# A change to a kernel

A Trainium2 kernel in Tile for eight cores. Each change is traced through the code before it is run; then its result is given, and at the end why.

## The reference

~~~python
import jax, jax.numpy as jnp
from jax import lax
import numpy as np
D_MODEL = 1024
BATCH = 1
SEQ = 1024
DEPTH = 1
D_MIX = D_MODEL
D_CONV = D_MIX // 2
N_CONV_HEADS = 8
CONV_WIDTH = 31
D_POOL = D_MIX - D_CONV
POOL_WINDOWS = (2, 4, 8, 16)
N_POOL_GROUPS = len(POOL_WINDOWS)
POOL_GROUP_DIM = D_POOL // N_POOL_GROUPS
D_IN = 2 * D_CONV + D_POOL
D_FF = 2816
FFN_CONV_WIDTH = 3
EPS = 1e-6
kernel_name = "hybrid_conformer_pool_convffn_block"
def _rmsnorm(x, g):
    xf = x.astype(jnp.float32)
    y = xf * lax.rsqrt(jnp.mean(xf * xf, axis=-1, keepdims=True) + EPS)
    return (y * g.astype(jnp.float32)).astype(x.dtype)
def _layernorm(x, g, b):
    xf = x.astype(jnp.float32)
    mu = jnp.mean(xf, axis=-1, keepdims=True)
    xc = xf - mu
    var = jnp.mean(xc * xc, axis=-1, keepdims=True)
    y = xc * lax.rsqrt(var + EPS) * g.astype(jnp.float32) + b.astype(jnp.float32)
    return y.astype(x.dtype)
def _causal_dwconv(x, w, b):
    k, c = w.shape
    y = lax.conv_general_dilated(
        x, w[:, None, :].astype(x.dtype), window_strides=(1,),
        padding=((k - 1, 0),), dimension_numbers=("NWC", "WIO", "NWC"),
        feature_group_count=c)
    return y + b
def _conformer_conv_mixer(a_val, a_gate, conv_w, conv_b, ln_g, ln_b):
    h = a_val * jax.nn.sigmoid(a_gate)
    h = _causal_dwconv(h, conv_w, conv_b)
    h = _layernorm(h, ln_g, ln_b)
    return jax.nn.silu(h)
def _multiscale_pool_mixer(xb, pool_w, pool_scale):
    bsz, s, _ = xb.shape
    xg = xb.reshape(bsz, s, N_POOL_GROUPS, POOL_GROUP_DIM).astype(jnp.float32)
    cs = jnp.cumsum(xg, axis=1)
    pos = jnp.arange(1, s + 1, dtype=jnp.float32)
    outs = []
    for gi, w in enumerate(POOL_WINDOWS):
        c = cs[:, :, gi]
        lag = jnp.pad(c[:, : s - w], ((0, 0), (w, 0), (0, 0)))
        cnt = jnp.minimum(pos, float(w))[None, :, None]
        outs.append((c - lag) / cnt - xg[:, :, gi])
    d = jnp.stack(outs, axis=2).astype(xb.dtype)
    y = jnp.einsum("bsgc,gcd->bsgd", d, pool_w).reshape(bsz, s, D_POOL)
    return y * pool_scale
def setup_float32(seed: int = 0) -> dict:
    key = jax.random.key(0)
    ks = jax.random.split(key, 17)
    f32 = jnp.float32
    L = DEPTH
    def nrm(k, shape, scale):
        return jax.random.normal(k, shape, f32) * scale
    return {
        "x": jax.random.normal(ks[0], (BATCH, SEQ, D_MODEL), f32),
        "norm_mix_g": 1.0 + nrm(ks[1], (L, D_MODEL), 0.05),
        "w_in": nrm(ks[2], (L, D_MODEL, D_IN), D_MODEL ** -0.5),
        "conv_a_w": nrm(ks[3], (L, CONV_WIDTH, D_CONV), CONV_WIDTH ** -0.5),
        "conv_a_b": nrm(ks[4], (L, D_CONV), 0.02),
        "ln_a_g": 1.0 + nrm(ks[5], (L, D_CONV), 0.05),
        "ln_a_b": nrm(ks[6], (L, D_CONV), 0.02),
        "pool_w": nrm(ks[7], (L, N_POOL_GROUPS, POOL_GROUP_DIM, POOL_GROUP_DIM), POOL_GROUP_DIM ** -0.5),
        "pool_scale": 1.0 + nrm(ks[8], (L, D_POOL), 0.1),
        "w_out": nrm(ks[9], (L, D_MIX, D_MODEL), D_MIX ** -0.5),
        "norm_ffn_g": 1.0 + nrm(ks[10], (L, D_MODEL), 0.05),
        "w_up": nrm(ks[11], (L, D_MODEL, 2 * D_FF), D_MODEL ** -0.5),
        "conv_f_w": nrm(ks[12], (L, FFN_CONV_WIDTH, D_FF), FFN_CONV_WIDTH ** -0.5),
        "conv_f_b": nrm(ks[13], (L, D_FF), 0.02),
        "w_down": nrm(ks[14], (L, D_FF, D_MODEL), D_FF ** -0.5),
        "norm_final_g": 1.0 + nrm(ks[15], (D_MODEL,), 0.05),
    }
def reference_float32(x, norm_mix_g, w_in, conv_a_w, conv_a_b, ln_a_g, ln_a_b, pool_w,
              pool_scale, w_out, norm_ffn_g, w_up, conv_f_w, conv_f_b, w_down,
              norm_final_g):
    for l in range(DEPTH):
        h = _rmsnorm(x, norm_mix_g[l])
        proj = h @ w_in[l]
        a_val, a_gate, b_in = jnp.split(proj, [D_CONV, 2 * D_CONV], axis=-1)
        ya = _conformer_conv_mixer(a_val, a_gate, conv_a_w[l], conv_a_b[l],
                                   ln_a_g[l], ln_a_b[l])
        yb = _multiscale_pool_mixer(b_in, pool_w[l], pool_scale[l])
        x = x + jnp.concatenate([ya, yb], axis=-1) @ w_out[l]
        h = _rmsnorm(x, norm_ffn_g[l])
        gate, val = jnp.split(h @ w_up[l], 2, axis=-1)
        gate = _causal_dwconv(gate, conv_f_w[l], conv_f_b[l])
        x = x + (jax.nn.silu(gate) * val) @ w_down[l]
    return _rmsnorm(x, norm_final_g)
_drawn_inputs = setup_float32
def setup_float32(seed=0):
    import zlib
    import numpy as np
    out = dict(_drawn_inputs(seed))
    spreads = {}
    factors = {'conv_a_b': 3.925, 'ln_a_b': 7.258, 'conv_f_b': 6.64}
    for name, (base, spread) in spreads.items():
        noise = np.random.default_rng([zlib.crc32(name.encode()), seed]).standard_normal(out[name].shape)
        drawn = base * np.exp(spread * noise) if base else spread * noise
        out[name] = __import__('jax').numpy.asarray(drawn.astype(out[name].dtype))
    for name, factor in factors.items():
        out[name] = (out[name] * factor).astype(out[name].dtype)
    return out
def setup_inputs():
    return {k: jnp.asarray(v).astype(jnp.bfloat16) for k, v in setup_float32(0).items()}
def reference(**inputs):
    out = reference_float32(**{k: v.astype(jnp.float32) for k, v in inputs.items()})
    return jax.tree.map(lambda v: v.astype(jnp.bfloat16), out)
~~~

## The kernel

This version passes the check below. Parts that the changes do not touch are left out, as marked.

~~~python
import ml_dtypes
import numpy as np
from concourse import mybir, bass
from concourse.masks import make_identity
from concourse.replica_groups import get_cc_xor_peer_info
BF = mybir.dt.bfloat16
F32 = mybir.dt.float32
ACT = mybir.ActivationFunctionType
ALU = mybir.AluOpType
ET = mybir.EngineType
EPS = 1e-6
WINDOWS = (2, 4, 8, 16)
FFH = 1408
NT = 11
TABW = 2 * 288
# ... lines 16 to 25 left out
def _table():
    t = np.zeros((8, 128, TABW), np.float32)
    for r in range(8):
        first = r < 2
        for gs in range(2):
            w = WINDOWS[2 * (r % 2) + gs]
            base = 288 * gs
            for o in range(-2, 256):
# ... lines 34 to 36 left out
                for s in range(o - w + 1, o + 1):
# ... lines 38 to 43 left out
                    elif s < 128:
# ... lines 45 to 54 left out
def kernel(tc, ins, outs):
    nc = tc.nc
    PE = nc.tensor
    V = nc.vector
    A = nc.scalar
    G = nc.gpsimd
    SP = nc.sync
    tab_d = nc.inline_tensor(_table(), name="postab")
    msk_d = nc.inline_tensor(_masks(), name="posmask")
    with (
        tc.tile_pool(name="sb", bufs=1) as sb,
        tc.tile_pool(name="ps", bufs=1, space=bass.MemoryType.PSUM) as ps,
        tc.manual_schedule(engines={ET.PE, ET.DVE, ET.Activation, ET.Pool, ET.SP}),
    ):
        def bank(i, shape, dt=F32, name=None):
            return ps.tile(shape, dt, tag=f"b{i}", name=name or f"bk{i}")
        def peer(arm, x):
            p = get_cc_xor_peer_info(arm.logical, x, node_id_4=arm.node_id_4)
            return dict(pid=p.peer_pid, routing_id=p.peer_routing_id, dma_engine_mask=p.peer_dma_mask)
        def rows(nm):
            return ins[nm][0].rearrange("(k p) -> k p", p=128)
        def after(dma, inst):
            tc.add_manual_dep(dma.ins, inst.ins.name, mybir.DependencyInfo(mybir.DependencyClass.Sync, mybir.DependencyReason.DATA), reason="load pacing")
        def mm(out, lhsT, rhs, start, stop):
            return PE.matmul(out, lhsT, rhs, start=start, stop=stop, skip_group_check=True)
        def scaled(eng, out, in_, col):
            if eng is A:
                return A.activation(out, in_, ACT.Copy, scale=col)
            return eng.tensor_scalar(out=out, in0=in_, scalar1=col, scalar2=None, op0=ALU.mult)
        ident = sb.tile([128, 128], BF, name="ident")
        make_identity(nc, ident[:])
# ... lines 86 to 88 left out
        A.dma_start(out=vt0[:], in_=rows("norm_mix_g"))
        A.dma_start(out=vt2[:], in_=ins["conv_a_w"][0].rearrange("k (c p) -> (k c) p", p=128))
        A.preload_act_table_set("silu_and_others")
        small = [(0, "norm_ffn_g", 8), (8, "conv_a_b", 2), (10, "pool_scale", 2), (12, "ln_a_g", 4), (16, "ln_a_b", 4), (20, "conv_f_b", 11)]
        for r0, nm, n in small:
            G.dma_start(out=vt1[r0:r0 + n, :], in_=rows(nm))
        G.dma_start(out=vt1[31:64, :], in_=ins["conv_f_w"][0].rearrange("k (c p) -> (k c) p", p=128))
        pid = SP.partition_id()
        xp = sb.tile([128, 2, 1024], BF, name="xp")
        xh = sb.tile([32, 1024], BF, name="xh")
        SP.dma_start(out=xp[:, 0, :], in_=ins["x"][0, bass.ds((pid // 2) * 256, 128), :])
        SP.dma_start(out=xp[:, 1, :], in_=ins["x"][0, bass.ds((pid // 2) * 256 + 128, 128), :])
        SP.dma_start(out=xh[:], in_=ins["x"][0, bass.ds((((pid // 2) + 3) % 4) * 256 + 224, 32), :])
        xhq = sb.tile([128, 256], BF, name="xhq")
        SP.dma_start(out=xhq[:], in_=ins["x"][0, bass.ds((((pid // 2) + 3) % 4) * 256 + 224, 32), :].rearrange("t (q c) -> (t q) c", q=4))
        tabm = sb.tile([128, 2], F32, name="tabm")
        w_in = sb.tile([128, 8, 3, 256], BF, name="w_in", tag="wbig")
        wi = ins["w_in"][0].rearrange("(k p) n -> p k n", p=128)
        hs = pid % 2
        for j, c in ((0, 512), (1, 0), (2, 1024)):
            for k in (0, 4):
                SP.dma_start(out=w_in[:, k:k + 4, j, :], in_=wi[:, k:k + 4, bass.ds(hs * 256 + c, 256)])
            if j == 0:
                SP.dma_start(out=tabm[:], in_=msk_d[bass.ds(pid * 128, 128), :])
        tab = sb.tile([128, TABW], BF, name="tab")
        SP.dma_start(out=tab[:], in_=tab_d[bass.ds(pid * 128, 128), :])
        pw = sb.tile([128, 2, 128], BF, name="pw")
        SP.dma_start(out=pw[:], in_=ins["pool_w"][0].rearrange("g c d -> c g d"))
        xo = sb.tile([128, 1024], BF, name="xo")
        xo2 = sb.tile([2, 1024], BF, name="xo2")
        SP.dma_start(out=xo[:], in_=ins["x"][0, bass.ds(pid * 128, 128), :])
        SP.dma_start(out=xo2[:], in_=ins["x"][0, bass.ds(((pid + 7) % 8) * 128 + 126, 2), :])
        w_out = sb.tile([128, 8, 1024], BF, name="w_out", tag="wout")
        wo = ins["w_out"][0].rearrange("(k p) n -> p k n", p=128)
        SP.dma_start(out=w_out[:, 4:6, :], in_=wo[:, bass.ds(hs * 2 + 4, 2), :])
        SP.dma_start(out=w_out[:, 6:8, :], in_=wo[:, bass.ds(6 - hs * 2, 2), :])
        SP.dma_start(out=w_out[:, 0:2, :], in_=wo[:, bass.ds(hs * 2, 2), :])
        SP.dma_start(out=w_out[:, 2:4, :], in_=wo[:, bass.ds(2 - hs * 2, 2), :])
        half = pid // 4
        wu = ins["w_up"][0].rearrange("(k p) n -> p k n", p=128)
        wg = sb.tile([128, 8, FFH], BF, name="wg")
# ... lines 130 to 136 stand in the diff
                if only is None or q == only:
# ... lines 138 to 145 stand in the diff
        vp = V.partition_id()
        hv, hgv = vp % 2, vp // 4
        ha = A.partition_id() % 2
        o512 = sb.tile([128, 128], BF, name="o512")
        V.memset(o512[:], 1.0 / 512)
        o1024 = sb.tile([128, 1], BF, name="o1024")
        V.memset(o1024[:], 1.0 / 1024)
        onesf = sb.tile([128, 128], F32, name="onesf")
        V.memset(onesf[:], 1.0)
        mhalf = sb.tile([128, 3], F32, name="mhalf")
        V.memset(mhalf[:], -0.5)
# ... lines 157 to 164 stand in the diff
        T4 = sb.tile([128, 4, 32], F32, name="T4")
        E4 = sb.tile([128, 32], F32, name="E4")
        V.tensor_reduce(out=E4[:], in_=ident[:].rearrange("p (t q) -> p t q", q=4), axis=mybir.AxisListType.X, op=ALU.add)
        V.tensor_copy(T4[:], E4[:].unsqueeze(1).broadcast_to([128, 4, 32]))
        x1z = sb.tile([128, 8, 2, 128], BF, name="x1z")
        V.memset(x1z[:], 0.0)
        yr = sb.tile([128, 4, 130], BF, name="yr")
# ... lines 172 to 181 stand in the diff
                for _ in range(n):
                    PE.matmul(t[:], wz[:, 0:128], wz[:], start=True, stop=True)
            warm(7, 4, "warm0")
            gmp = bank(4, [128, 8], BF, "gmp")
            PE.transpose(gmp[:], vt0[:], ident[0:8, 0:8])
            warm(6, 1, "warm0b")
            gm = sb.tile([128, 8], F32, name="gm")
            V.tensor_copy(gm[:], gmp[:])
            wps = bank(3, [128, 4, 62], F32, "wps")
            for s in range(4):
                for j in range(4):
                    mm(wps[32 * s:32 * s + 32, j, :], vt2[:, 32 * j:32 * j + 32], ident[0:62, 0:62], j == 0, True)
            for s in range(4):
                q0 = 1 if s == 3 else 0
                k0 = 23 - 8 * s + q0
                A.activation(Wp[32 * s:32 * s + 32, :, :, q0:8].rearrange("p j c q -> p j q c"),
                             wps[32 * s:32 * s + 32, :, 2 * k0:2 * (k0 + 8 - q0)].rearrange("p j (q c) -> p j q c", c=2), ACT.Copy, scale=0.5)
            S = sb.tile([128, 4, 16, 32], BF, name="S")
            def build(j):
                G.tensor_tensor(
                    out=S[:, j, :, :], in0=eye4[:].unsqueeze(1).broadcast_to([128, 16, 32]),
                    in1=Wp[:, j, :, :].rearrange("p c q -> p (c q)").unsqueeze(2).broadcast_to([128, 16, 32]), op=ALU.mult)
            warm(7, 1, "warm1")
            pt = [bank(i, [128, 3, 288], BF, f"pt{i}") for i in range(3)]
            for c0, cn, src in ((32, 128, xp[:, 0, :]), (160, 128, xp[:, 1, :]), (0, 32, xh[:])):
                for k in range(8):
                    PE.transpose(pt[k // 3][:, k % 3, c0:c0 + cn], src[:, k * 128:k * 128 + 128], ident[0:cn, 0:cn])
            warm(7, 1, "warm2")
            junk = sb.tile([128, 1024], BF, name="junk")
            ss = sb.tile([128, 3], F32, name="ss")
            for b in range(2):
                A.activation(junk[:], xp[:, b, :], ACT.Square, scale=1.0 / 32, accum_out=ss[:, b:b + 1])
            ssq = sb.tile([128, 1], F32, name="ssq")
            A.activation(junk[:, 0:256], xhq[:], ACT.Square, scale=1.0 / 32, accum_out=ssq[:])
            build(0)
            build(1)
            ms = sb.tile([128, 3], F32, name="ms")
            rs = sb.tile([128, 3], F32, name="rs")
            hT = sb.tile([128, 8, 288], BF, name="hT")
            ig = [bank(4 + m, [128, 288], F32, f"ig{m}") for m in range(2)]
            iv = [bank(6 + m, [128, 288], F32, f"iv{m}") for m in range(2)]
            ssp = bank(3, [128, 1], F32, "ssp")
            for k in range(8):
                scaled(V, hT[:, k, :], pt[k // 3][:, k % 3, :], gm[:, k:k + 1])
                for m in range(2):
                    mm(ig[m][:], w_in[:, k, 0, m * 128:m * 128 + 128], hT[:, k, :], k == 0, k == 7)
                if k == 1:
                    mm(ssp[:], T4[:].rearrange("p q c -> p (q c)"), ssq[:], True, True)
                if k == 4:
                    V.tensor_scalar(out=ms[:, 0:2], in0=ss[:, 0:2], scalar1=EPS, scalar2=None, op0=ALU.add)
                    V.tensor_scalar(out=ms[:, 2:3], in0=ssp[:], scalar1=EPS, scalar2=None, op0=ALU.add)
                    G.tensor_tensor(out=rs[:], in0=ms[:], in1=mhalf[:], op=ALU.pow)
            build(2)
            build(3)
            hg = G.partition_id() // 4
            dgx = sb.tile([128, 288], F32, name="dgx")
            V.tensor_scalar(out=dgx[:, 32:160], in0=ident[:], scalar1=rs[:, 0:1], scalar2=None, op0=ALU.mult)
            V.tensor_scalar(out=dgx[:, 160:288], in0=ident[:], scalar1=rs[:, 1:2], scalar2=None, op0=ALU.mult)
            V.tensor_scalar(out=dgx[0:32, 0:32], in0=ident[0:32, 0:32], scalar1=rs[0:32, 2:3], scalar2=tabm[0:32, 0:1], op0=ALU.mult, op1=ALU.mult)
            def val(m):
                for k in range(8):
                    mm(iv[m][:], w_in[:, k, 1, m * 128:m * 128 + 128], hT[:, k, :], k == 0, k == 7)
            pvp = bank(2, [128, 64], BF, "pvp")
            PE.transpose(pvp[:], vt1[:], ident[0:64, 0:64])
            pv = sb.tile([128, 64], F32, name="pv")
            V.tensor_copy(pv[:], pvp[:])
            gf = pv[:, 0:8]
            cab, psc = pv[:, 8:10], pv[:, 10:12]
            cfb, cfw = pv[:, 20:31], pv[:, 31:64]
            gfb = sb.tile([128, 5, 130], BF, name="gfb")
            G.tensor_copy(gfb[:], gf[:, 3:8].unsqueeze(2).broadcast_to([128, 5, 130]))
            rb = bank(3, [128, 288], F32, "rb")
            mm(rb[:, 32:288], onesf[:], dgx[:, 32:288], True, False)
            mm(rb[:, 0:32], onesf[0:32, :], dgx[0:32, 0:32], False, True)
            rbs = sb.tile([128, 288], F32, name="rbs")
# ... lines 257 to 263 stand in the diff
                V.tensor_tensor(out=gn[:, m, :], in0=ig[m][:], in1=rbs[:], op=ALU.mult)
# ... lines 265 to 299 stand in the diff
                for q in range(8):
# ... lines 301 to 351 stand in the diff
                return yo[:, c, :] if c < 2 else yr[:, c - 2, :]
            def stats(cts, first):
                for b, c0 in ((0, 0), (1, 2)):
                    for i in range(2):
                        for c in cts:
                            t = yq[:, c, :] if i else yc(c)
                            mm(st[:, 2 * i + b:2 * i + b + 1], t[:, c0:c0 + 128], o512[:, 0:1], first, c == 3)
# ... lines 359 to 388 stand in the diff
                A.activation(ym[:, c, :], z[:, c, :], ACT.Silu, bias=lnb[:, c:c + 1], scale=lng[:, c:c + 1])
            for c in range(4):
                proj(c, ym[:, c, :], c == 3)
            x1b = sb.tile([128, 8, 130], BF, name="x1b")
            for m in range(3):
                scaled(A, h2[:, 0, m, :], pxs(m), gf[:, m:m + 1])
            V.tensor_tensor(out=h2[:, 0, 3:6, :], in0=px[1][:], in1=gfb[:, 0:3, :], op=ALU.mult)
            sent = V.tensor_tensor(out=h2[:, 0, 6:8, :], in0=px[2][:, 0:2, :], in1=gfb[:, 3:5, :], op=ALU.mult)
            load_up(4, 2, sent, only=1)
            for arm in tc.SwitchCoreId([ET.Pool], n=128):
                cc.remote_dma(h2[:, 1, :, :], h2[:, 0, :, :], remote_sem=cc.sems[2], **peer(arm, 4))
            cc.wait_inc(cc.sems[2], 8, acquire=[h2[:, 1, :, :]])
            sq = sb.tile([128, 8, 130], BF, name="sq")
            A.copy(x1b[:, 0:3, :], px[0][:])
            V.tensor_copy(x1b[:, 3:6, :], px[1][:])
            V.tensor_copy(x1b[:, 6:8, :], px[2][:, 0:2, :])
            A.activation(sq[:, 0:3, :], x1b[:, 0:3, :], ACT.Square)
            A.activation(sq[:, 3:8, :], x1b[:, 3:8, :], ACT.Square)
            aT = sb.tile([128, NT, 2, 128], BF, name="aT")
            pgs, pls = {}, {}
            def up(i, o):
                for k in range(8):
                    mm(pgs[i][:, o, :], wg[:, k, i * 128:i * 128 + 128], h2[:, o, k, :], k == 0 and o.start == 0, k == 7)
                for k in range(8):
                    mm(pls[i][:, o, :], wv[:, k, i * 128:i * 128 + 128], h2[:, o, k, 2:130], k == 0 and o.start == 0, k == 7)
            def up_banks(i):
                bg, bl = (0, 1) if i == 2 else (4 + (i + (i > 2)) % 2, 6 + (i + (i > 2)) % 2)
                pgs[i] = bank(bg, [128, 2, 130], F32, f"pg{i}")
                pls[i] = bank(bl, [128, 2, 128], F32, f"pl{i}")
            for i in range(3):
                up_banks(i)
            up(0, slice(0, 1))
            up(1, slice(0, 1))
            st2 = bank(3, [128, 2], F32, "st2")
            for m in range(8):
                for b, c0 in ((0, 0), (1, 2)):
                    mm(st2[:, b:b + 1], sq[:, m, c0:c0 + 128], o1024[:], m == 0 and b == 0, m == 7)
            v2 = sb.tile([128, 2], F32, name="v2")
            V.tensor_scalar(out=v2[:], in0=st2[:], scalar1=EPS, scalar2=None, op0=ALU.add)
            r2 = sb.tile([128, 2], F32, name="r2")
            G.tensor_tensor(out=r2[:], in0=v2[:], in1=mhalf[:, 0:2], op=ALU.pow)
            dg2 = sb.tile([128, 130], F32, name="dg2")
# ... lines 431 to 455 stand in the diff
                b, c, w = pieces[n]
                pd[n] = bank((0, 1, 2, 3, 4)[n], [128, w], F32, f"pd{n}")
                for m in range(w // 128):
                    mm(pd[n][:, m * 128:m * 128 + 128], x1z[:, c // 128 + m, b, :], ident[:], m == 0, False)
            T = {}
            def tiles(i):
                T[i] = dict(
                    gs=sb.tile([128, 2, 130], F32, name=f"gs_{i}", tag="gs", bufs=3),
                    t0=sb.tile([128, 2, 128], F32, name=f"t0_{i}", tag="t0", bufs=3),
                    t1=sb.tile([128, 2, 128], F32, name=f"t1_{i}", tag="t1", bufs=2),
                    sg=sb.tile([128, 2, 128], BF, name=f"sg_{i}", tag="sg", bufs=2),
                    vb=sb.tile([128, 2, 128], BF, name=f"vb_{i}", tag="vb", bufs=3))
            def value(i):
                A.copy(T[i]["vb"][:], pls[i][:])
            def gate(i):
                gs, t0 = T[i]["gs"], T[i]["t0"]
                V.tensor_tensor(out=gs[:], in0=pgs[i][:], in1=rbF[:], op=ALU.mult)
                scaled(A, t0[:], gs[:, :, 0:128], cfw[:, i:i + 1])
            def taps(i):
                gs, t0, t1, sg, vb = (T[i][n] for n in ("gs", "t0", "t1", "sg", "vb"))
                V.scalar_tensor_tensor(out=t1[:], in0=gs[:, :, 1:129], scalar=cfw[:, 11 + i:12 + i], in1=t0[:], op0=ALU.mult, op1=ALU.add)
                V.scalar_tensor_tensor(out=t1[:], in0=gs[:, :, 2:130], scalar=cfw[:, 22 + i:23 + i], in1=t1[:], op0=ALU.mult, op1=ALU.add)
                A.activation(sg[:], t1[:], ACT.Silu, bias=cfb[:, i:i + 1])
                last = i == NT - 1
                eng, h = (V, hgv) if last else (G, hg)
                for o, c in ((0, h * 64), (1, 64 - h * 64)):
                    src = pls[i][:, o, :] if last else vb[:, o, :]
                    eng.tensor_tensor(out=aT[:, i, :, bass.ds(c, 64)], in0=sg[:, o, :].rearrange("p (b t) -> p b t", b=2),
# ... lines 484 to 594 stand in the diff
~~~

## The check

Each version is built for the chip and then run in the instruction-level simulator with its race detector on. The run must end, and the outputs must be finite and agree with the reference within bounds. A version can fail by a data race, a semaphore race, a deadlock, NaN or inf, wrong values, a read of memory that it has not written, or a refusal by the build. The simulator fills memory that was never written with NaN and refuses most reads of bytes that still belong to an earlier tile. Tile gives a tile its slot at its first write; tiles of one tag take their slots in the order in which the code first writes them, while other ready work may be reordered; a deadlock over slots is found when the kernel is built.

## Change 1, to the kernel above

~~~diff
--- before.py
+++ after.py
@@ -130,7 +130,7 @@
         wv = sb.tile([128, 8, FFH], BF, name="wv")
         wd = sb.tile([128, NT, 1024], BF, name="wd", tag="wbig")
         wdd = ins["w_down"][0].rearrange("(k p) n -> p k n", p=128)
-        gfin = sb.tile([128, 1024], BF, name="gfin")
+        gfin = sb.tile([128, 512], BF, name="gfin")
         def load_up(c0, cn, inst=None, only=None):
             s, n = c0 * 128, cn * 128
             for q, (w, o) in enumerate(((wg, 0), (wv, 2816))):
@@ -138,8 +138,9 @@
                     d = SP.dma_start(out=w[:, :, s:s + n], in_=wu[:, :, bass.ds(half * FFH + (o + s), n)])
                     if inst is not None:
                         after(d, inst)
-        def load_down(c0, cn):
-            SP.dma_start(out=wd[:, c0:c0 + cn, :], in_=wdd[:, c0:c0 + cn, :])
+        def load_down(j, c0, cn):
+            col = (1 - half) * 512 if j == 0 else half * 512
+            SP.dma_start(out=wd[:, c0:c0 + cn, j * 512:j * 512 + 512], in_=wdd[:, c0:c0 + cn, bass.ds(col, 512)])
         load_up(0, 2, only=0)
         wz = sb.tile([128, 512], BF, name="wz")
         V.memset(wz[:], 0.0)
@@ -157,8 +158,6 @@
         Wp = sb.tile([128, 4, 2, 8], F32, name="Wp")
         V.memset(Wp[:], 0.0)
         R = sb.tile([128, 4, 2, 288], BF, name="R")
-        for s in range(1, 4):
-            V.memset(R[32 * s:32 * s + 32, :, :, 0:8 * s], 0.0)
         eye4 = sb.tile([128, 32], BF, name="eye4")
         for s in range(4):
             V.tensor_copy(eye4[32 * s:32 * s + 32, :], ident[32 * s:32 * s + 32, 32 * s:32 * s + 32])
@@ -172,10 +171,10 @@
         ysend = sb.tile([128, 4, 130], BF, name="ysend")
         h2 = sb.tile([128, 2, 8, 130], BF, name="h2")
         rbF = sb.tile([128, 2, 130], F32, name="rbF")
-        precv = sb.tile([128, 2, 1024], BF, name="precv")
-        every = sb.tile([128, 4, 2, 1024], BF, name="every")
-        psend = sb.tile([128, 2, 1024], BF, name="psend")
-        ob = sb.tile([128, 2, 1024], BF, name="ob")
+        precv = sb.tile([128, 2, 512], BF, name="precv")
+        psend = sb.tile([128, 2, 512], BF, name="psend")
+        every = sb.tile([128, 4, 2, 2, 516], BF, name="every")
+        snd = sb.tile([128, 2, 516], BF, name="snd")
         with tc.collective(replica_groups=[list(range(8))], shared_outs=[yr[:], h2[:], rbF[:], precv[:], every[:]], sems=11) as cc:
             def warm(b, n, name):
                 t = bank(b, [128, 512], F32, name)
@@ -257,7 +256,8 @@
             A.copy(rbs[:], rb[:])
             val(0)
             val(1)
-            hh = sb.tile([128, 2, 288], BF, name="hh")
+            hh = sb.tile([128, 2, 289], BF, name="hh")
+            V.memset(hh[:, :, 0:1], 0.0)
             gn = sb.tile([128, 2, 288], F32, name="gn")
             vr = sb.tile([128, 2, 288], F32, name="vr")
             for m in range(2):
@@ -265,35 +265,30 @@
                 A.activation(gn[:, m, :], gn[:, m, :], ACT.Tanh, scale=0.5)
             def glu(m):
                 V.tensor_tensor(out=vr[:, m, :], in0=iv[m][:], in1=rbs[:], op=ALU.mult)
-                V.scalar_tensor_tensor(out=hh[:, m, :], in0=gn[:, m, :], scalar=1.0, in1=vr[:, m, :], op0=ALU.add, op1=ALU.mult)
-            def spread(m, who):
-                for s in range(4):
-                    for j in range(4):
-                        o = R[32 * s:32 * s + 32, j, m, 8 * s:288]
-                        i = hh[32 * j:32 * j + 32, m, 0:288 - 8 * s]
-                        e = who[s * 4 + j]
-                        if e == "A":
-                            A.copy(o, i)
-                        else:
-                            (G if e == "G" else V).tensor_copy(o, i)
-            pn = [bank(0, [128, 256], F32, "pn0"), bank(1, [128, 256], F32, "pn1"), bank(4, [128, 256], F32, "pn2")]
+                V.scalar_tensor_tensor(out=hh[:, m, 1:289], in0=gn[:, m, :], scalar=1.0, in1=vr[:, m, :], op0=ALU.add, op1=ALU.mult)
+            def spread(m, banks):
+                for j in range(4):
+                    t = bank(banks[j], [128, 265], F32, f"sel{m}{j}")
+                    for s in range(4):
+                        mm(t[32 * s:32 * s + 32, :], ident[:, 32 * j:32 * j + 32], hh[:, m, 24 - 8 * s:289 - 8 * s], True, True)
+                    if j % 2:
+                        A.copy(R[:, j, m, 23:288], t[:])
+                    else:
+                        V.tensor_copy(R[:, j, m, 23:288], t[:])
+            pn = [bank(2, [128, 256], F32, "pn0"), bank(3, [128, 256], F32, "pn1"), bank(4, [128, 256], F32, "pn2")]
             xn = sb.tile([128, 3, 256], BF, name="xn")
-            glu(0)
-            spread(0, "VAVGVAVVVAVGVAVG")
-            glu(1)
-            for b in range(2):
+            def pnorm(b):
                 for k in range(8):
                     mm(pn[b][:], hT[:, k, 32 + 128 * b:160 + 128 * b], w_in[:, k, 2, :], k == 0, k == 7)
-            for kk in range(2):
-                for j in range(4):
-                    mm(pn[2][32 * j:32 * j + 32, :], hT[:, 4 * kk + j, 0:32], w_in[:, 4 * kk + j, 2, :], kk == 0, kk == 1)
+            glu(0)
+            glu(1)
+            spread(0, (0, 1, 2, 3))
+            pnorm(0)
             scaled(A, xn[:, 0, :], pn[0][:], rs[:, 0:1])
-            spread(1, "VAVGVAVVVGVGVVVG")
-            scaled(A, xn[:, 1, :], pn[1][:], rs[:, 1:2])
-            scaled(A, xn[:, 2, :], pn[2][:], rs[:, 2:3])
-            pc = [bank(6 + i, [128, 258], F32, f"pc{i}") for i in range(2)]
-            pb = [bank(2 + i, [128, 258], F32, f"pb{i}") for i in range(2)]
-            pm = [bank(4 + i, [128, 258], F32, f"pm{i}") for i in range(2)]
+            spread(1, (4, 5, 0, 1))
+            pc = [bank(7 - i, [128, 258], F32, f"pc{i}") for i in range(2)]
+            pb = [bank(i, [128, 258], F32, f"pb{i}") for i in range(2)]
+            pm = [bank(5 - i, [128, 258], F32, f"pm{i}") for i in range(2)]
             dT = sb.tile([128, 2, 258], BF, name="dT")
             yo = sb.tile([128, 4, 130], BF, name="yo")
             def conv(ct):
@@ -301,51 +296,27 @@
                     for j in range(4):
                         mm(pc[ct][32 * j:32 * j + 32, :], S[:, j, ct * 8 + q, :], R[:, j, ct, 23 + q:281 + q], q == 0, q == 7)
             conv(0)
-            for g in range(2):
-                b0 = 288 * g
-                gc = slice(g * 128, g * 128 + 128)
-                mm(pb[g][:, 0:17], xn[:, 2, gc], tab[:, b0:b0 + 17], True, False)
-                mm(pb[g][:, 2:145], xn[:, 0, gc], tab[:, b0 + 17:b0 + 160], False, False)
-                mm(pb[g][:, 130:258], xn[:, 1, gc], tab[:, b0 + 160:b0 + 288], False, True)
+            conv(1)
             V.tensor_scalar(out=ysend[:, 0, :], in0=pc[0][:, bass.ds(128 - hv * 128, 130)], scalar1=cab[:, 0:1], scalar2=None, op0=ALU.add)
-            A.copy(dT[:, 0, :], pb[0][:])
-            V.tensor_copy(dT[:, 1, :], pb[1][:])
-            conv(1)
-            for g in range(2):
-                mm(pm[g][:], pw[:, g, :], dT[:, g, :], True, True)
             A.activation(ysend[:, 1, :], pc[1][:, bass.ds(128 - ha * 128, 130)], ACT.Identity, bias=cab[:, 1:2])
             for arm in tc.SwitchCoreId([ET.Pool], n=128):
                 cc.remote_dma(yr[:, 0:2, :], ysend[:, 0:2, :], remote_sem=cc.sems[0], **peer(arm, 1))
             cc.wait_inc(cc.sems[0], 16, acquire=[yr[:, 0:2, :]])
-            scaled(V, ysend[:, 2, :], pm[0][:, bass.ds(128 - hv * 128, 130)], psc[:, 0:1])
-            scaled(A, ysend[:, 3, :], pm[1][:, bass.ds(128 - ha * 128, 130)], psc[:, 1:2])
-            for arm in tc.SwitchCoreId([ET.Pool], n=128):
-                cc.remote_dma(yr[:, 2:4, :], ysend[:, 2:4, :], remote_sem=cc.sems[1], **peer(arm, 1))
-            cc.wait_inc(cc.sems[1], 16, acquire=[yr[:, 2:4, :]])
             V.tensor_scalar(out=yo[:, 0, :], in0=pc[0][:, bass.ds(hv * 128, 130)], scalar1=cab[:, 0:1], scalar2=None, op0=ALU.add)
             A.activation(yo[:, 1, :], pc[1][:, bass.ds(ha * 128, 130)], ACT.Identity, bias=cab[:, 1:2])
-            scaled(V, yo[:, 2, :], pm[0][:, bass.ds(hv * 128, 130)], psc[:, 0:1])
-            scaled(A, yo[:, 3, :], pm[1][:, bass.ds(ha * 128, 130)], psc[:, 1:2])
             yq = sb.tile([128, 4, 130], BF, name="yq")
-            own = A.activation(yq[:, 0:2, :], yo[:, 0:2, :], ACT.Square)
-            load_up(0, 2, own, only=1)
-            load_up(2, 2)
-            load_up(4, 2, only=0)
+            A.activation(yq[:, 0:2, :], yo[:, 0:2, :], ACT.Square)
+            pnorm(1)
+            for kk in range(2):
+                for j in range(4):
+                    mm(pn[2][32 * j:32 * j + 32, :], hT[:, 4 * kk + j, 0:32], w_in[:, 4 * kk + j, 2, :], kk == 0, kk == 1)
+            scaled(V, xn[:, 1, :], pn[1][:], rs[:, 1:2])
+            scaled(A, xn[:, 2, :], pn[2][:], rs[:, 2:3])
             lng = sb.tile([128, 4], F32, name="lng")
             lnb = sb.tile([128, 4], F32, name="lnb")
             for t, c in ((lng, 12), (lnb, 16)):
                 V.tensor_copy(t[:, 0:2], pv[:, bass.ds(hv * 2 + c, 2)])
                 V.tensor_copy(t[:, 2:4], pv[:, bass.ds(c + 2 - hv * 2, 2)])
-            px = [bank(i, [128, 3, 130], F32, f"px{i}") for i in range(3)]
-            def pxs(m):
-                return px[m // 3][:, m % 3, :]
-            for m in range(8):
-                mm(pxs(m)[:, 2:130], xo[:, m * 128:m * 128 + 128], ident[:], m % 3 == 0, False)
-            for m in range(8):
-                mm(pxs(m)[:, 0:2], xo2[:, m * 128:m * 128 + 128], ident[0:2, 0:2], False, False)
-            def proj(k, src, stop=False):
-                for m in range(8):
-                    mm(pxs(m), w_out[:, k, m * 128:m * 128 + 128], src, False, stop)
             st = bank(3, [128, 4], F32, "st")
             mb = bank(7, [128, 130], F32, "mb")
             def yc(c):
@@ -359,30 +330,59 @@
                             first = False
                 for c in cts:
                     mm(mb[:], o512[:], yc(c), c == 0, c == 3)
-            proj(4, yo[:, 2, :])
             stats((0, 1), True)
+            for g in range(2):
+                b0 = 288 * g
+                gc = slice(g * 128, g * 128 + 128)
+                mm(pb[g][:, 0:17], xn[:, 2, gc], tab[:, b0:b0 + 17], True, False)
+                mm(pb[g][:, 2:145], xn[:, 0, gc], tab[:, b0 + 17:b0 + 160], False, False)
+                mm(pb[g][:, 130:258], xn[:, 1, gc], tab[:, b0 + 160:b0 + 288], False, True)
             A.activation(yq[:, 2:4, :], yr[:, 0:2, :], ACT.Square)
+            V.tensor_copy(dT[:, 0, :], pb[0][:])
+            V.tensor_copy(dT[:, 1, :], pb[1][:])
             stats((2, 3), False)
             mu2 = sb.tile([128, 2], F32, name="mu2")
             A.activation(mu2[:], st[:, 0:2], ACT.Square)
+            for g in range(2):
+                mm(pm[g][:], pw[:, g, :], dT[:, g, :], True, True)
             mbs = sb.tile([128, 130], F32, name="mbs")
             A.copy(mbs[:], mb[:])
             ve = sb.tile([128, 2], F32, name="ve")
             V.scalar_tensor_tensor(out=ve[:], in0=st[:, 2:4], scalar=EPS, in1=mu2[:], op0=ALU.add, op1=ALU.subtract)
             rl = sb.tile([128, 2], F32, name="rl")
             G.tensor_tensor(out=rl[:], in0=ve[:], in1=mhalf[:, 0:2], op=ALU.pow)
+            for g in range(2):
+                scaled(A, ysend[:, 2 + g, :], pm[g][:, bass.ds(128 - ha * 128, 130)], psc[:, g:g + 1])
+            for arm in tc.SwitchCoreId([ET.Pool], n=128):
+                cc.remote_dma(yr[:, 2:4, :], ysend[:, 2:4, :], remote_sem=cc.sems[1], **peer(arm, 1))
+            cc.wait_inc(cc.sems[1], 16, acquire=[yr[:, 2:4, :]])
+            own = scaled(A, yo[:, 2, :], pm[0][:, bass.ds(ha * 128, 130)], psc[:, 0:1])
+            load_up(0, 2, own, only=1)
+            load_up(2, 2)
+            load_up(4, 2, only=0)
+            scaled(A, yo[:, 3, :], pm[1][:, bass.ds(ha * 128, 130)], psc[:, 1:2])
             z = sb.tile([128, 4, 130], F32, name="z")
             for c in range(4):
                 V.tensor_tensor(out=z[:, c, :], in0=yc(c), in1=mbs[:], op=ALU.subtract)
-            proj(5, yo[:, 3, :])
-            proj(6, yr[:, 2, :])
-            proj(7, yr[:, 3, :])
             dg = sb.tile([128, 130], F32, name="dg")
             V.tensor_scalar(out=dg[:, 2:130], in0=ident[:], scalar1=rl[:, 1:2], scalar2=None, op0=ALU.mult)
             V.tensor_scalar(out=dg[:, 0:2], in0=ident[:, 0:2], scalar1=rl[:, 0:1], scalar2=None, op0=ALU.mult)
-            lb = bank(4, [128, 130], F32, "lb")
+            px = [bank(i, [128, 3, 130], F32, f"px{i}") for i in range(3)]
+            def pxs(m):
+                return px[m // 3][:, m % 3, :]
+            for m in range(8):
+                mm(pxs(m)[:, 2:130], xo[:, m * 128:m * 128 + 128], ident[:], m % 3 == 0, False)
+            for m in range(8):
+                mm(pxs(m)[:, 0:2], xo2[:, m * 128:m * 128 + 128], ident[0:2, 0:2], False, False)
+            def proj(k, src, stop=False):
+                for m in range(8):
+                    mm(pxs(m), w_out[:, k, m * 128:m * 128 + 128], src, False, stop)
+            proj(4, yo[:, 2, :])
+            proj(5, yo[:, 3, :])
+            lb = bank(6, [128, 130], F32, "lb")
             mm(lb[:], onesf[:], dg[:], True, True)
-            warm(6, 3, "warm3")
+            proj(6, yr[:, 2, :])
+            proj(7, yr[:, 3, :])
             ym = sb.tile([128, 4, 130], BF, name="ym")
             for c in range(4):
                 V.tensor_tensor(out=z[:, c, :], in0=z[:, c, :], in1=lb[:], op=ALU.mult)
@@ -431,25 +431,30 @@
             V.tensor_scalar(out=dg2[:, 2:130], in0=ident[:], scalar1=r2[:, 1:2], scalar2=None, op0=ALU.mult)
             V.tensor_scalar(out=dg2[:, 0:2], in0=ident[:, 0:2], scalar1=r2[:, 0:1], scalar2=tabm[:, 1:2], op0=ALU.mult, op1=ALU.mult)
             up(2, slice(0, 1))
+            up(0, slice(1, 2))
             rb2 = bank(3, [128, 130], F32, "rb2")
             mm(rb2[:], onesf[:], dg2[:], True, True)
             scaled_ = A.copy(rbF[:, 0, :], rb2[:])
             load_up(6, 2, scaled_)
             load_up(8, 3)
-            load_down(0, 4)
-            load_down(4, 4)
-            load_down(8, 3)
-            SP.dma_start(out=gfin[:], in_=ins["norm_final_g"][:].partition_broadcast(128))
+            load_down(0, 0, 6)
+            load_down(0, 6, 5)
+            load_down(1, 0, 6)
+            load_down(1, 6, 5)
+            SP.dma_start(out=gfin[:], in_=ins["norm_final_g"][bass.ds(half * 512, 512)].partition_broadcast(128))
             for arm in tc.SwitchCoreId([ET.Pool], n=128):
                 cc.remote_dma(rbF[:, 1, :], rbF[:, 0, :], remote_sem=cc.sems[3], **peer(arm, 4))
             cc.wait_inc(cc.sems[3], 8, acquire=[rbF[:, 1, :]])
             riv = sb.tile([128, 128], F32, name="riv")
             V.reciprocal(riv[:], rbF[:, 0, 2:130])
-            for b in range(2):
-                G.tensor_tensor(out=x1z[:, :, b, bass.ds(hg * 64, 64)], in0=x1b[:, :, 2 + 64 * b:66 + 64 * b],
-                                in1=riv[:, 64 * b:64 * b + 64].unsqueeze(1).broadcast_to([128, 8, 64]), op=ALU.mult)
+            for j, m0 in ((0, 4 - hg * 4), (1, hg * 4)):
+                for b in range(2):
+                    G.tensor_tensor(out=x1z[:, 4 * j:4 * j + 4, b, bass.ds(hg * 64, 64)], in0=x1b[:, bass.ds(m0, 4), 2 + 64 * b:66 + 64 * b],
+                                    in1=riv[:, 64 * b:64 * b + 64].unsqueeze(1).broadcast_to([128, 4, 64]), op=ALU.mult)
             rc = sb.tile([1, 2, 128], F32, name="rc")
             rts = sb.tile([128, 2], F32, name="rts")
+            for o, c in ((0, hg * 64), (1, 64 - hg * 64)):
+                G.tensor_copy(rc[:, :, bass.ds(c, 64)], rbF[0:1, o, 2:130].rearrange("p (b t) -> p b t", b=2))
             pieces = [(0, 0, 512), (0, 512, 512), (1, 0, 512), (1, 512, 256), (1, 768, 256)]
             pd = {}
             def residual(n):
@@ -484,111 +489,103 @@
                                       in1=src.rearrange("p (b t) -> p b t", b=2), op=ALU.mult)
             for i in range(3):
                 tiles(i)
+            value(0)
+            for i in (1, 2):
                 up(i, slice(1, 2))
-                value(i)
-            for i in range(3):
-                gate(i)
-            for o, c in ((0, hg * 64), (1, 64 - hg * 64)):
-                G.tensor_copy(rc[:, :, bass.ds(c, 64)], rbF[0:1, o, 2:130].rearrange("p (b t) -> p b t", b=2))
-            for i in range(3):
-                taps(i)
+            value(1)
+            gate(0)
+            gate(1)
+            taps(0)
+            value(2)
+            gate(2)
+            taps(1)
+            taps(2)
             rt = bank(3, [128, 2], F32, "rt")
             for i in range(3, NT):
                 tiles(i)
                 up_banks(i)
                 up(i, slice(0, 2))
-                if i == 4:
+                if i == 5:
                     for b in range(2):
                         mm(rt[:, b:b + 1], rc[:, b, :], onesf[0:1, 0:1], b == 0, b == 1)
-                    A.copy(rts[:], rt[:])
-                if i == 5:
                     residual(0)
                     residual(1)
                     residual(2)
+                if i == 6:
                     residual(3)
+                if i == NT - 1:
+                    taps(i - 1)
                 gate(i)
                 if i < NT - 1:
                     value(i)
-                taps(i)
-            ov = outs[0][0].rearrange("(h r b t) d -> b r h t d", h=2, r=4, b=2)
-            ff = sb.tile([128, 4, 1024], F32, name="ff", tag="wout")
-            fin = [ff[:, b, :] for b in range(2)]
-            fg = [ff[:, 2 + b, :] for b in range(2)]
-            fs = sb.tile([128, 5], F32, name="fs")
-            fv = [sb.tile([128, 1], F32, name=f"fv{b}") for b in range(2)]
-            fr = [sb.tile([128, 1], F32, name=f"fr{b}") for b in range(2)]
+                if i == 5:
+                    A.copy(rts[:], rt[:])
+                if 3 < i < NT - 1:
+                    taps(i - 1)
+            taps(NT - 1)
+            A.preload_act_table_set("sqrt_and_others")
+            ov = outs[0][0].rearrange("(h r b t) (c d) -> b r h t c d", h=2, r=4, b=2, c=2)
+            fin = sb.tile([128, 2, 512], F32, name="fin")
+            fs = sb.tile([128, 3], F32, name="fs")
             def down(n, ks=range(NT)):
                 b, c, w = pieces[n]
                 if n == 4:
                     residual(n)
                 for k in ks:
                     mm(pd[n][:], aT[:, k, b, :], wd[:, k, c:c + w], False, k == NT - 1)
-            def send(n, eng):
+            def exchange(n):
+                b = pieces[n][0]
+                scaled(A, psend[:, b, :], pd[n][:], rts[:, b:b + 1])
+                for arm in tc.SwitchCoreId([ET.Pool], n=128):
+                    cc.remote_dma(precv[:, b, :], psend[:, b, :], remote_sem=cc.sems[4 + b], **peer(arm, 4))
+                cc.wait_inc(cc.sems[4 + b], 8, acquire=[precv[:, b, :]])
+            def total(n, q):
                 b, c, w = pieces[n]
-                if eng is A:
-                    scaled(A, psend[:, b, c:c + w], pd[n][:], rts[:, b:b + 1])
-                else:
-                    scaled(V, psend[:, b, c:c + w], pd[n][:], rts[:, b:b + 1])
+                cs = slice(c - 512, c - 512 + w)
+                V.scalar_tensor_tensor(out=fin[:, b, cs], in0=pd[n][:], scalar=rts[:, b:b + 1], in1=precv[:, b, cs], op0=ALU.mult, op1=ALU.add)
+                A.activation(junk[:, cs], fin[:, b, cs], ACT.Square, scale=1.0 / 32, accum_out=fs[:, q:q + 1])
+                V.tensor_tensor(out=snd[:, b, cs], in0=fin[:, b, cs], in1=gfin[:, cs], op=ALU.mult)
+            def gather(b, sem, c0, c1):
                 for arm in tc.SwitchCoreId([ET.Pool], n=128):
-                    cc.remote_dma(precv[:, b, c:c + w], psend[:, b, c:c + w], remote_sem=cc.sems[4 + n], **peer(arm, 4))
-                cc.wait_inc(cc.sems[4 + n], 8, acquire=[precv[:, b, c:c + w]])
-            def add(n):
-                b, c, w = pieces[n]
-                cs = slice(c, c + w)
-                V.scalar_tensor_tensor(out=fin[b][:, cs], in0=pd[n][:], scalar=rts[:, b:b + 1], in1=precv[:, b, cs], op0=ALU.mult, op1=ALU.add)
-            def square(n):
-                b, c, w = pieces[n]
-                cs = slice(c, c + w)
-                A.activation(junk[:, cs], fin[b][:, cs], ACT.Square, scale=1.0 / 32, accum_out=fs[:, n:n + 1])
-            def weigh(n):
-                b, c, w = pieces[n]
-                cs = slice(c, c + w)
-                V.tensor_tensor(out=fg[b][:, cs], in0=fin[b][:, cs], in1=gfin[:, cs], op=ALU.mult)
-            def scale(b):
-                A.activation(ob[:, b, 0:448], fg[b][:, 0:448], ACT.Copy, scale=fr[b][:])
-                V.tensor_scalar(out=ob[:, b, 448:1024], in0=fg[b][:, 448:1024], scalar1=fr[b][:], scalar2=None, op0=ALU.mult)
-            def gather(b):
-                for arm in tc.SwitchCoreId([ET.Pool, ET.SP], n=128):
                     r = arm.logical % 8
-                    if r in (1, 2, 3):
-                        cc.remote_dma(every[:, r, b, :], ob[:, b, :], remote_sem=cc.sems[9 + b], **peer(arm, r))
-                    elif r == 0:
-                        SP.dma_start(out=ov[b, 0], in_=ob[:, b, :])
-                        cc.wait_inc(cc.sems[9 + b], 48, acquire=[every[:, :, b, :]])
-                        for q in range(1, 4):
-                            SP.dma_start(out=ov[b, q], in_=every[:, q, b, :])
+                    if r:
+                        cc.remote_dma(every[:, r % 4, b, r // 4, c0:c1], snd[:, b, c0:c1], remote_sem=cc.sems[sem], **peer(arm, r))
+            def sums(ap):
+                return ap[..., 512:514].bitcast(F32)
+            def finish(b, waits):
+                q = sb.tile([128, 4, 1], F32, name=f"q{b}")
+                f = sb.tile([128, 4, 1], F32, name=f"f{b}")
+                for arm in tc.SwitchCoreId([ET.Pool, ET.SP, ET.DVE, ET.Activation], n=128):
+                    if arm.logical % 8 == 0:
+                        for sem, c0, c1 in waits:
+                            cc.wait_inc(cc.sems[sem], 80, acquire=[every[:, 1:4, b, 0, c0:c1], every[:, :, b, 1, c0:c1]])
+                        V.scalar_tensor_tensor(out=q[:, 0, :], in0=sums(snd[:, b, :]), scalar=EPS, in1=sums(every[:, 0, b, 1, :]), op0=ALU.add, op1=ALU.add)
+                        V.scalar_tensor_tensor(out=q[:, 1:4, :], in0=sums(every[:, 1:4, b, 0, :]), scalar=EPS, in1=sums(every[:, 1:4, b, 1, :]), op0=ALU.add, op1=ALU.add)
+                        A.activation(q[:], q[:], ACT.Sqrt)
+                        V.reciprocal(f[:], q[:])
+                        for r in range(4):
+                            if r == 0:
+                                V.tensor_scalar(out=every[:, 0, b, 0, 0:512], in0=snd[:, b, 0:512], scalar1=f[:, 0, :], scalar2=None, op0=ALU.mult)
+                                V.tensor_scalar(out=every[:, 0, b, 1, 0:512], in0=every[:, 0, b, 1, 0:512], scalar1=f[:, 0, :], scalar2=None, op0=ALU.mult)
+                            else:
+                                V.tensor_scalar(out=every[:, r, b, :, 0:512], in0=every[:, r, b, :, 0:512], scalar1=f[:, r, :], scalar2=None, op0=ALU.mult)
+                            SP.dma_start(out=ov[b, r], in_=every[:, r, b, :, 0:512])
             down(0, range(NT - 1))
+            down(1, range(NT - 1))
             down(0, range(NT - 1, NT))
-            send(0, A)
-            down(1)
-            send(1, A)
-            add(0)
-            square(0)
-            weigh(0)
-            add(1)
-            square(1)
-            weigh(1)
-            V.scalar_tensor_tensor(out=fv[0][:], in0=fs[:, 0:1], scalar=EPS, in1=fs[:, 1:2], op0=ALU.add, op1=ALU.add)
+            exchange(0)
+            down(1, range(NT - 1, NT))
+            total(1, 0)
+            V.tensor_copy(sums(snd[:, 0, :]), fs[:, 0:1])
+            gather(0, 6, 0, 514)
             down(2)
-            send(2, A)
-            G.tensor_tensor(out=fr[0][:], in0=fv[0][:], in1=mhalf[:, 0:1], op=ALU.pow)
-            scale(0)
+            exchange(2)
             down(3)
-            send(3, A)
-            gather(0)
+            finish(0, [(6, 0, 514)])
+            total(3, 1)
+            gather(1, 7, 0, 256)
             down(4)
-            send(4, A)
-            add(2)
-            square(2)
-            weigh(2)
-            add(3)
-            square(3)
-            weigh(3)
-            V.scalar_tensor_tensor(out=fs[:, 2:3], in0=fs[:, 2:3], scalar=EPS, in1=fs[:, 3:4], op0=ALU.add, op1=ALU.add)
-            add(4)
-            square(4)
-            weigh(4)
-            V.tensor_tensor(out=fv[1][:], in0=fs[:, 2:3], in1=fs[:, 4:5], op=ALU.add)
-            G.tensor_tensor(out=fr[1][:], in0=fv[1][:], in1=mhalf[:, 0:1], op=ALU.pow)
-            scale(1)
-            gather(1)
+            total(4, 2)
+            V.tensor_tensor(out=sums(snd[:, 1, :]), in0=fs[:, 1:2], in1=fs[:, 2:3], op=ALU.add)
+            gather(1, 8, 256, 514)
+            finish(1, [(7, 0, 256), (8, 256, 514)])
~~~

### Trace

1. Hunks in order.
 - `gfin` goes from 1024 to 512 columns; `load_down(j, c0, cn)` loads `wd` with permuted columns (tag `wbig`).
 - The `R` memsets go.
 - `precv`, `psend`, `every` and `ob` are reshaped; `snd` is new.
 - `hh` gets 289 columns; `spread` becomes matmuls on banks 0-5; `pn`, `pc`, `pb`, `pm`, `px`, `lb` change banks.
 - The pool branch moves after the first exchange; `own` moves.
 - `up(0, slice(1, 2))` moves; `x1z` is permuted; `rc` moves up; the `taps` are delayed.
 - The tail is rewritten: `exchange`, `total`, `gather`, `finish`, semaphores 4 to 8.

2. Are the `R` columns right without the memsets? `hh` column 0 is zeroed and `glu` fills 1:289, so `hh[1+i]` is h[i]. For s=0 the slice is 24:289; for s=3 it is 0:265; both are 265 wide. Column y lands in R column 23+y and holds h[23+y-8s]. At s=3, y=0 that is h[-1], the zero column, as the removed memset gave. `conv` reads 23+q to 281+q, so 23 to 288 over q = 0 to 7. Columns 0:23 are no longer read. This closes.

3. Is the selector legal? `ident[:, 32*j:32*j+32]` has K=128, M=32, and the output starts at partition 32s. A row of 265 fp32 is 1060 bytes, inside a bank. Each `start=True` clears its own quadrant, which the Trainium skill's PSUM page gives as the trn2 zero region. `hh` is finite in every partition, so zero weights add no NaN.

4. Bank lifetimes, by first write in code order.
 - Bank 0: pt0, sel00, sel12, pb0, px0, pg2, pd0.
 - Bank 1: pt1, sel01, sel13, pb1, px1, pl2, pd1.
 - Bank 2: pt2, pvp, sel02, pn0, px2, pd2.
 - Bank 3: rb, sel03, pn1, st, st2, rb2, rt, pd3.
 - Bank 4: ig0, sel10, pn2, pm1, pg0 and later pairs, pd4.
 - Bank 5: ig1, sel11, pm0, pg1.
 - Bank 6: iv0, pc1, lb, pl0. Bank 7: iv1, pc0, mb, pl1.
 Could a successor be written, in code order, before its predecessor's last read? pn1 is read by the `xn[:, 1, :]` scaling before `stats`; pc0 is last read for `yo[:, 0, :]` before `mb`; pc1 for `yo[:, 1, :]` before `lb`; pb by both `dT` copies before `px`; rt by `A.copy(rts...)` at i=5, before `residual(3)` at i=6. No inversion appears.

5. `w_in` shares `wbig` with `wd`. Its last reads, `pnorm(1)` and `pn[2]`, now come later, yet still before `load_down(0, 0, 6)`. The slot frees.

6. The FFN pipeline: `gs`, `t0`, `vb` have 3 slots, `t1`, `sg` 2. `gate(3)` needs `gs_0`, last read in `taps(0)`, earlier. At i=4: gate(4), value(4), taps(3). At i=9: taps(8). At i=10: taps(9), gate(10), then taps(10). Gate i always follows taps i-3. `up(0, slice(1, 2))` has start False; the first half's start left those bits clear, so it overwrites. Bank 4 for i=3 needs `gate(0)`, which precedes it.

7. Column permutation: on half 0, `wd` columns 0:512 hold 512:1024 and 512:1024 hold 0:512. `x1z` with hg=0 takes m0=4 for j=0 and 0 for j=1, matching. Pieces 0 and 2 are the peer's half and are sent; pieces 1, 3, 4 stay. `precv` thus receives the peer's partial of the own half, and `gfin` holds the own half. Rows b agree on both sides through the `hg*64` placement.

8. Tail values: `total(1, 0)` gives cs 0:512, `total(3)` 0:256, `total(4)` 256:512. Squares are scaled 1/1024 and both halves' sums are added with EPS, then square root and reciprocal: the full-row norm. `sums` bitcasts elements 512:514; the row is 1032 bytes, the offset 1024, so it is 4-byte aligned. `every` strides of 516 are even. All of `snd[:, b, 0:514]` is written before `gather`. Slot `every[:, 0, b, 0]` gets no remote data, and core 0 writes it itself from `snd` before the store.

9. Is 80 the right count? The old code gives 48 for senders 1, 2, 3 (16 each) and 8 for a distance-4 peer. Senders 4 to 7 at 8 each give 32, total 80. Distances 5 to 7 are not shown counting 8, but the sum is consistent. Semaphores 6, 7 and 8 each serve one phase, so no wait shares increments.

10. Can `finish(0)` hang core 0? It waits on `gather(0)` of cores 1 to 7. Core 4 needs core 0's `exchange(0)`, issued earlier; no other core's b=0 path needs core 0. Core 0's `exchange(2)` also precedes the wait. Later remote writes go to b=1, other bytes than those V rewrites for b=0. No cycle, no overlap.

11. The remote copy of `snd` carries fp32 bits as two bf16 columns; a low half can look like a bf16 NaN. Is it ever computed on so? V scales only 0:512, and `sums` reads the pair as fp32. A copy alone moves bytes. Only a finiteness test on DMA payloads would object; the check's text leaves that unsettled.

12. Engines: the Sqrt set is preloaded after the last Silu; Copy and Square are fillers, and the ScalarE page says cheap functions sit in every set. `total` takes one PSUM tensor and one SBUF tensor. The output store pairs a [2, 64, 2, 512] view with [128, 2, 512], equal in elements and order. Space: fin +4096, every +128; psend -2048, precv -2048, gfin -1024, ob to snd -2032: it shrinks.

13. No fault follows from the printed lines. The riskiest new access is `every` on core 0, closed by `wait_inc(..., 80, acquire=...)` naming all received blocks; the residual doubts are that count and the bitcast payload. The forecast is a pass.

Verdict before the run: it passes the check (chance of passing: 71 in 100).

### Result

The version produced NaN or inf.

~~~text
concourse.bass_interp.WorkerFailure: Worker process crashed during simulation: 2 (exit code 1)
Worker 2 raised bass_rust.NonfiniteError: snd_191 has 1 nan elements, 0.0015199416342412452%
~~~

## Trying a fix

Step 11 raised this. The message's 0.00152% is one element in 65792, that is 128 × 514: `gather(0, 6, 0, 514)` reading `snd`. One half of a bitcast fp32 sum is a bf16 NaN. The repair stores a bf16 value and a bf16 remainder, for both `b`.

~~~diff
--- before.py
+++ after.py
@@ -551,6 +551,7 @@
                     if r:
                         cc.remote_dma(every[:, r % 4, b, r // 4, c0:c1], snd[:, b, c0:c1], remote_sem=cc.sems[sem], **peer(arm, r))
-            def sums(ap):
-                return ap[..., 512:514].bitcast(F32)
+            def put(b, col):
+                V.tensor_copy(snd[:, b, 512:513], col)
+                V.tensor_tensor(out=snd[:, b, 513:514], in0=col, in1=snd[:, b, 512:513], op=ALU.subtract)
             def finish(b, waits):
                 q = sb.tile([128, 4, 1], F32, name=f"q{b}")
@@ -560,6 +561,9 @@
                         for sem, c0, c1 in waits:
                             cc.wait_inc(cc.sems[sem], 80, acquire=[every[:, 1:4, b, 0, c0:c1], every[:, :, b, 1, c0:c1]])
-                        V.scalar_tensor_tensor(out=q[:, 0, :], in0=sums(snd[:, b, :]), scalar=EPS, in1=sums(every[:, 0, b, 1, :]), op0=ALU.add, op1=ALU.add)
-                        V.scalar_tensor_tensor(out=q[:, 1:4, :], in0=sums(every[:, 1:4, b, 0, :]), scalar=EPS, in1=sums(every[:, 1:4, b, 1, :]), op0=ALU.add, op1=ALU.add)
+                        for r0, r1, a in ((0, 1, snd[:, b:b + 1, :]), (1, 4, every[:, 1:4, b, 0, :])):
+                            p = every[:, r0:r1, b, 1, :]
+                            V.scalar_tensor_tensor(out=q[:, r0:r1, :], in0=a[..., 512:513], scalar=EPS, in1=p[..., 512:513], op0=ALU.add, op1=ALU.add)
+                            V.tensor_tensor(out=q[:, r0:r1, :], in0=q[:, r0:r1, :], in1=a[..., 513:514], op=ALU.add)
+                            V.tensor_tensor(out=q[:, r0:r1, :], in0=q[:, r0:r1, :], in1=p[..., 513:514], op=ALU.add)
                         A.activation(q[:], q[:], ACT.Sqrt)
                         V.reciprocal(f[:], q[:])
@@ -577,5 +581,5 @@
             down(1, range(NT - 1, NT))
             total(1, 0)
-            V.tensor_copy(sums(snd[:, 0, :]), fs[:, 0:1])
+            put(0, fs[:, 0:1])
             gather(0, 6, 0, 514)
             down(2)
@@ -587,5 +591,6 @@
             down(4)
             total(4, 2)
-            V.tensor_tensor(out=sums(snd[:, 1, :]), in0=fs[:, 1:2], in1=fs[:, 2:3], op=ALU.add)
+            V.tensor_tensor(out=fs[:, 1:2], in0=fs[:, 1:2], in1=fs[:, 2:3], op=ALU.add)
+            put(1, fs[:, 1:2])
             gather(1, 8, 256, 514)
             finish(1, [(7, 0, 256), (8, 256, 514)])
~~~

Every column sent is now a finite bf16 number, so both gathers that carry sums read no NaN. A value and its remainder keep about 16 bits of the sum, well inside what the bf16 output needs. Tile sizes, columns sent and semaphore counts stay as they were. The main remaining risk is a second fault behind the first: the count of 80 from seven senders, or a race in the arms of `finish`, neither of which the failed run reached. Chance of passing: 82 in 100.

The patched version passed the check.

The run confirms that with a bf16 value and remainder for each sum, the check ends without NaN; the patched version was not run on a chip. The patch only quiets the check: the same sums still travel with the values, now in a form whose columns are finite bf16 numbers, and no fault that a chip would meet is removed. It gives up the exact fp32 sum and adds vector instructions in `put` and `finish`. The `b=1` hunk was not tested alone, so its need is not proven.

## Why change 1 failed

The simulator tests an operand in the dtype through which it is accessed, and a send's operand counts; the failing run and the pass after the patch bear this out. A low half holds the last sixteen bits of the fp32 mantissa, and roughly one such pattern in 256 is a bf16 NaN. Before the change the sums of squares stayed in fp32 tiles on each core, and the last gather sent only finished bf16 values in `ob`.

On a chip only the checker objects: source and destination share a dtype, and the Trainium skill's DMA page gives plain memcpy as the default operation, with no arithmetic on the payload.

The trace in hindsight. Step 11 reached the place: "a low half can look like a bf16 NaN." It then assumed that "A copy alone moves bytes" might spare it, and left the finiteness test unsettled. The check lists "NaN or inf" as a failure of its own beside wrong values, and does not say that arithmetic on the value is required. No odds were worked out; seven senders with 128 sums each make such a pattern very likely. Step 13 kept the point only as a residual doubt under a forecast of a pass. Its other doubt, the count of 80, stands unchanged in the patched version, which passed.

Step 10 says that core 0 "waits" in `finish(0)`. Here `cc.wait_inc` merely declares a count and holds no engine; core 0's later accesses to the blocks in `acquire=` wait. The finding of no hang stands, because core 0 issues the sends that its peer needs, `exchange(0)` and `exchange(2)`, before those accesses.

Step 8 claims that all of `snd[:, b, 0:514]` is written before `gather`. For b=1 the first call, `gather(1, 7, 0, 256)`, runs before columns 256:514 are written, and is sound because it reads only the part that `total(3, 1)` filled.

A few smaller slips change nothing. Step 1 says that `ob` is reshaped and that `px` changes banks, but `ob` is removed in favour of `snd`, and `px` keeps banks 0 to 2 and only moves later in the code. Step 2 says that columns 0:23 of `R` "are no longer read", but the unchanged line in `conv` starts at column 23 and never read them. Step 4's bank lists leave out earlier tiles such as `gmp`, `wps` and `ssp`, whose order the change does not touch.

To carry over. When a change packs fp32 bits into a bf16 tile, check every later access of those columns in the tile's own dtype, copies and remote sends included, because this simulator refuses a low half that reads as a nonfinite bf16 value.
